# A change to a kernel

A Trainium2 kernel in Tile. Each change is traced through the code before it is run; then its result is given, and at the end why.

## The inputs

From the reference program:

~~~python
D_MODEL = 2048
BATCH = 1
SEQ = 512
DEPTH = 1
D_MIX = D_MODEL
D_RNN = D_MIX // 2
RNN_BLOCKS = 16
RNN_BLOCK = D_RNN // RNN_BLOCKS
CONV_WIDTH = 4
LRU_C = 8.0
MLA_HEADS = 8
QK_NOPE = 128
QK_ROPE = 64
V_HEAD = 128
D_ATT = MLA_HEADS * V_HEAD
Q_LORA = 512
KV_LORA = 512
ROPE_THETA = 10000.0
Q_BLOCK = 128
EPS = 1e-6
IN_SPLITS = (D_RNN, D_RNN, Q_LORA, KV_LORA, QK_ROPE, D_ATT)
D_IN = D_RNN + D_RNN + Q_LORA + KV_LORA + QK_ROPE + D_ATT
ADA_SCALE = 0.5
kernel_name = "hymba_rglru_mla_adaln_layer"
_drawn_inputs = setup_inputs
def setup_inputs(seed: int = 0) -> dict:
    key = jax.random.key(seed)
    ks = jax.random.split(key, 24)
    f32 = jnp.float32
    nrm = lambda k, shape, s: jax.random.normal(k, shape, f32) * s
    gain = lambda k, n: 1.0 + 0.02 * jax.random.normal(k, (DEPTH, n), f32)
    x = jax.random.normal(ks[0], (BATCH, SEQ, D_MODEL), f32)
    c = jax.random.normal(ks[1], (BATCH, D_MODEL), f32)
    offsets = jax.random.randint(ks[2], (BATCH, 1), 0, 1024, dtype=jnp.int32)
    positions = offsets + jnp.arange(SEQ, dtype=jnp.int32)[None, :]
    u = jax.random.uniform(ks[3], (DEPTH, D_RNN), f32, 0.9, 0.999)
    sl = u ** (1.0 / LRU_C)
    lru_lambda = jnp.log(sl) - jnp.log1p(-sl)
    return {
        "x": x,
        "c": c,
        "positions": positions,
        "w_ada": nrm(ks[4], (DEPTH, D_MODEL, 3 * D_MODEL), ADA_SCALE * D_MODEL ** -0.5),
        "b_ada": nrm(ks[5], (DEPTH, 3 * D_MODEL), 0.01),
        "w_in": nrm(ks[6], (DEPTH, D_MODEL, D_IN), D_MODEL ** -0.5),
        "conv_w": nrm(ks[7], (DEPTH, CONV_WIDTH, D_RNN), CONV_WIDTH ** -0.5),
        "conv_b": nrm(ks[8], (DEPTH, D_RNN), 0.01),
        "w_rg_a": nrm(ks[9], (DEPTH, RNN_BLOCKS, RNN_BLOCK, RNN_BLOCK), RNN_BLOCK ** -0.5),
        "b_rg_a": nrm(ks[10], (DEPTH, D_RNN), 0.01),
        "w_rg_x": nrm(ks[11], (DEPTH, RNN_BLOCKS, RNN_BLOCK, RNN_BLOCK), RNN_BLOCK ** -0.5),
        "b_rg_x": nrm(ks[12], (DEPTH, D_RNN), 0.01),
        "lru_lambda": lru_lambda,
        "q_a_norm": gain(ks[13], Q_LORA),
        "w_uq": nrm(ks[14], (DEPTH, Q_LORA, MLA_HEADS * (QK_NOPE + QK_ROPE)), Q_LORA ** -0.5),
        "kv_a_norm": gain(ks[15], KV_LORA),
        "w_ukv": nrm(ks[16], (DEPTH, KV_LORA, MLA_HEADS * (QK_NOPE + V_HEAD)), KV_LORA ** -0.5),
        "q_norm_nope": gain(ks[17], QK_NOPE),
        "q_norm_rope": gain(ks[18], QK_ROPE),
        "k_norm_nope": gain(ks[19], QK_NOPE),
        "k_norm_rope": gain(ks[20], QK_ROPE),
        "w_out": nrm(ks[21], (DEPTH, D_MIX, D_MODEL), D_MIX ** -0.5),
    }
def setup_inputs(seed=0):
    import zlib
    import numpy as np
    out = dict(_drawn_inputs(seed))
    spreads = {}
    factors = {'b_ada': 5.21,
     'conv_b': 8.0,
     'b_rg_a': 200.0,
     'b_rg_x': 64.0,
     'q_a_norm': 8.0,
     'w_uq': 3.6,
     'kv_a_norm': 8.0,
     'q_norm_nope': 8.0,
     'q_norm_rope': 8.0,
     'k_norm_nope': 8.0,
     'k_norm_rope': 8.0}
    for name, (base, spread) in spreads.items():
        noise = np.random.default_rng([zlib.crc32(name.encode()), seed]).standard_normal(out[name].shape)
        drawn = base * np.exp(spread * noise) if base else spread * noise
        out[name] = __import__('jax').numpy.asarray(drawn.astype(out[name].dtype))
    for name, factor in factors.items():
        out[name] = (out[name] * factor).astype(out[name].dtype)
    return out
~~~

## The kernel

This version passes the check below. Parts that the changes do not touch are left out, as marked.

~~~python
import itertools
import math
from contextlib import ExitStack, nullcontext
import numpy as np
import concourse.bass as bass
import concourse.bacc as bacc
import concourse.tile as tile
from concourse import mybir
from concourse.bass_utils import run_bass_kernel_spmd
F32 = mybir.dt.float32
F32R = mybir.dt.float32r
BF16 = mybir.dt.bfloat16
I32 = mybir.dt.int32
AF = mybir.ActivationFunctionType
ALU = mybir.AluOpType
AX = mybir.AxisListType
P = 128
S = 512
D = 2048
NK = D // P
NT = S // P
CHUNKS = ((0, 2), (2, 2), (4, 5), (9, 7))
EPS = 1e-6
MLA_H = 8
WIDE = (3, 2, 2)
NARROW = (6, 3, 3)
NPRE = 1
NPOST = 2
NU = 20
NS = 8
NRB = 5
GROUP = (4, 2, 1, 1)
RSTEPS = {1: 4, 2: 5, 3: 6, 4: 12, 5: 14, 6: 14, 7: 15, 8: 15}
MORDER = tuple(range(8)) + tuple(range(20, 24)) + tuple(range(16, 20)) + tuple(range(8, 16)) + tuple(range(24, 32))
TK = (7, 10, 10, 10, 10)
GSTART = 20
XSTEPS = (36, 40)
P0 = 8
SETUP = (0, 2)
WARM = (6, 0)
SQ_V = (1, 3, 5, 7)
EV_V = (2, 5, 8, 17)
NACC = 6
GRATE = 1.1
BANKS = dict(u=(0, 1, 3), f=(2,), sc=(4, 5), tp=(6,), op=(6,), tq=(7,), oa=(2, 3, 0, 1, 7, 4, 5, 6))
QUOTA = (13, 6, 5, 6, 10)
MAGIC = 12582912.0
C_BADA, C_CW, C_CB, C_BA, C_BX, C_LAM, C_QA, C_KVA, NVEC = 0, 48, 80, 88, 96, 104, 112, 116, 120
R_QN, R_KN, R_QR, R_KR, R_IF, R_ID, R_MK, NROW = 0, 128, 256, 320, 384, 416, 544, 672
TWO_PI = 2.0 * math.pi
def _cut(v, q):
    return round(v / q) * q
P1C = _cut(TWO_PI, 2.0 ** -9)
P2C = _cut(TWO_PI - P1C, 2.0 ** -21)
P3C = TWO_PI - P1C - P2C
def _mod2pi(v):
    return v - round(v / TWO_PI) * TWO_PI
C20, C8 = _mod2pi(2.0 ** 20), _mod2pi(256.0)
C20H, C8H = _cut(C20, 2.0 ** -9), _cut(C8, 2.0 ** -9)
INV_FREQ = np.array([
    1.0, 0.7498942017555237, 0.5623413324356079, 0.4216965138912201,
    0.3162277638912201, 0.23713736236095428, 0.17782793939113617, 0.1333521455526352,
    0.10000000149011612, 0.07498941570520401, 0.05623412877321243, 0.04216964915394783,
    0.03162277862429619, 0.0237137358635664, 0.017782794311642647, 0.01333521492779255,
    0.009999999776482582, 0.007498942315578461, 0.005623413249850273, 0.0042169648222625256,
    0.003162277862429619, 0.0023713738191872835, 0.0017782794311642647, 0.0013335214462131262,
    0.0010000000474974513, 0.0007498941849917173, 0.000562341301701963, 0.00042169648804701865,
    0.0003162277862429619, 0.0002371373848291114, 0.00017782794020604342, 0.0001333521504420787,
], np.float32)
def body(ctx, nc, tc, a):
    V, G, A, PE, DMA = nc.vector, nc.gpsimd, nc.scalar, nc.tensor, nc.sync
    last_tab = [None]
    def act(out, in_, func, **kw):
        return A.activation(out=out, in_=in_, func=func, **kw)
    def tab(out, in_, func, **kw):
        if last_tab[0] is None:
            i = act(out, in_, func, **kw)
        else:
            with tc.issue_after(last_tab[0]):
                i = act(out, in_, func, **kw)
        last_tab[0] = i.ins if hasattr(i, "ins") else i
        return i
    def stt(out, in0, scalar, in1, op0, op1, **kw):
        return V.scalar_tensor_tensor(out=out, in0=in0, scalar=scalar, in1=in1, op0=op0, op1=op1, **kw)
    mark = [None]
    def behind():
        return tc.issue_after(mark[0]) if mark[0] is not None else nullcontext()
    def ins_of(i):
        return i.ins if hasattr(i, "ins") else i
    def ts(o, i, s1, s2, o0, o1=None):
        if s2 is None:
            return V.tensor_scalar(out=o, in0=i, scalar1=s1, scalar2=None, op0=o0)
        return V.tensor_scalar(out=o, in0=i, scalar1=s1, scalar2=s2, op0=o0, op1=o1)
    def tt(o, x, y, op):
        return V.tensor_tensor(out=o, in0=x, in1=y, op=op)
    def split(hi, lo, src):
        act(hi, src, AF.Copy)
        return tt(lo, src, hi.bitcast(F32), ALU.subtract)
    def mm(out, lhsT, rhs, start, stop, **kw):
        return PE.matmul(out=out, lhsT=lhsT, rhs=rhs, start=start, stop=stop, **kw)
    def mm3(out, wh, wl, xh, xl, start, stop, **kw):
        mm(out, wh, xh, start, False, **kw)
        mm(out, wh, xl, False, False, **kw)
        mm(out, wl, xh, False, stop, **kw)
    def cols(i):
        return slice(i * P, (i + 1) * P)
    def mm_hi(out, wh, c0, xs, start, **kw):
        for i, (xh, xl) in enumerate(xs):
            mm(out, wh[:, cols(c0 + i)], xh, start and i == 0, False, **kw)
            mm(out, wh[:, cols(c0 + i)], xl, False, False, **kw)
    def mm_lo(out, wl, c0, xs, stop, **kw):
        for i, (xh, _) in enumerate(xs):
            last = mm(out, wl[:, cols(c0 + i)], xh, False, stop and i == len(xs) - 1, **kw)
        return last
    def mm3s(out, wh, wl, xs, start, stop):
        mm_hi(out, wh, 0, xs, start)
        mm_lo(out, wl, 0, xs, stop)
    def run(gen):
        for _ in gen:
            pass
    ctx.enter_context(tc.manual_schedule(engines={mybir.EngineType.SP}))
    cst = ctx.enter_context(tc.tile_pool(name="cst", bufs=1))
    pj = ctx.enter_context(tc.tile_pool(name="pj", bufs=1))
    big = ctx.enter_context(tc.tile_pool(name="big", bufs=1))
    psp = ctx.enter_context(tc.tile_pool(name="psp", bufs=1, space=bass.MemoryType.PSUM))
    wctx = ExitStack()
    WT = ("wraw", "whi", "wlo")
    wpool = [[wctx.enter_context(tc.tile_pool(name=t, bufs=1)) for t in WT], 2 * S, WIDE]
    p1ctx = ExitStack()
    p1 = p1ctx.enter_context(tc.tile_pool(name="p1", bufs=1))
    cyc = {}
    def banks(**kinds):
        for kind, lst in kinds.items():
            cyc[kind] = itertools.cycle(lst)
    def bank(kind, name):
        return psp.tile([P, S], F32, tag=f"b{next(cyc[kind])}", name=name)
    banks(mm=(0, 1, 2, 3, 4, 5), aux=(6, 7))
    def pjt(n, dt=F32, name=None):
        return pj.tile([P, S], dt, tag=f"pj{n}", name=name or f"pj{n}")
    def bigt(n, name, dt=F32):
        return big.tile([P, 2, S], dt, tag=f"B{n}", name=name)
    raws = itertools.cycle((None, None, None, 16, 17))
    def wtile(tag, name, dt=F32R):
        pools, n, bufs = wpool
        i = WT.index(tag)
        return pools[i].tile([P, n], dt, tag=tag, name=name, bufs=bufs[i])
    def wraw():
        n = next(raws) if wpool[1] > S and extra_raw[0] else None
        return wtile("wraw", "wraw", F32) if n is None else bigt(n, "wraw").rearrange("p k s -> p (k s)")
    extra_raw = [True]
    wlast = [None]
    def wload(src, n, after=None):
        raw = wraw()
        DMA.dma_start(out=raw[:, :n], in_=src)
        hi, lo = wtile("whi", "whi"), wtile("wlo", "wlo")
        act(hi[:, :n], raw[:, :n], AF.Copy)
        with tc.issue_after(after) if after is not None else nullcontext():
            wlast[0] = ins_of(tt(lo[:, :n], raw[:, :n], hi[:, :n].bitcast(F32), ALU.subtract))
        return hi, lo
    NB = 18
    vec = cst.tile([P, NVEC], F32, name="vec")
    row = cst.tile([P, NROW], F32, name="row")
    pos_i = cst.tile([P, NT], I32, name="pos_i")
    ident = row[:, R_ID:R_ID + P]
    ones = cst.tile([P, P], F32, name="ones")
    mhalf = cst.tile([P, 8], F32, name="mhalf")
    mod = cst.tile([P, 48], F32, name="mod")
    modh = cst.tile([P, 48], F32, name="modh")
    rl = cst.tile([P, 2, 2, NT], F32, name="rl")
    qtab = cst.tile([P, 2, NT, 64], F32, name="qtab")
    ktab = pjt(33, F32, "ktab").rearrange("p (f i c) -> p f i c", f=2, i=NT)
    sp8 = cst.tile([P, 8], F32, name="sp8")
    nsp8 = cst.tile([P, 8], F32, name="nsp8")
    kst_h = cst.tile([P, S], F32R, name="kst_h")
    kst_l = cst.tile([P, S], F32R, name="kst_l")
    ccol = p1.tile([P, NK], F32, name="ccol")
    A.dma_start(out=ccol, in_=a["ccol"])
    c4i = bigt(6, "c4i").rearrange("p k s -> p (k s)")[0:4, :S + 4]
    A.dma_start(out=c4i, in_=a["c4i"])
    c4, id4 = c4i[:, :S], c4i[:, S:]
    V.memset(ones, 1.0)
    V.memset(mhalf, -0.5)
    def rsq(out, ss, scale, n):
        G.tensor_scalar(out=out, in0=ss, scalar1=scale, scalar2=EPS, op0=ALU.mult, op1=ALU.add)
        G.tensor_tensor(out=out, in0=out, in1=mhalf[:, :n], op=ALU.pow)
    cb = p1.tile([P, 4, S], F32, name="cb")
    ch, cl = (pjt(9 + i, F32R, f"c4{n}")[0:4] for i, n in enumerate("hl"))
    sel = pjt(11, F32R, "sel")[0:4].rearrange("p (q o) -> p q o", q=4)
    junk = p1.tile([P, S], BF16, name="junk")
    V.memset(junk, 1.0)
    banks(cps=(0, 1, 2, 3), mr=(4, 5), un=(6, 4, 5, 0, 1, 2, 3), aux=(7,))
    junk_ps = bank("aux", "junk_ps")
    pe_last = [None]
    def chain(f):
        with tc.issue_after(pe_last[0]) if pe_last[0] is not None else nullcontext():
            i = f()
        pe_last[0] = ins_of(i)
        return i
    def warm(n):
        for _ in range(n):
            chain(lambda: mm(junk_ps, junk[:, :P], junk, True, True))
    xt = {}
    xn = [0]
    def xslot(name):
        n = xn[0]
        xn[0] += 1
        return pjt((36, 37, 34, 35)[n % 4], F32, name)
    def xload(k, keep=False):
        xt[k] = pjt(34 + k, F32, f"x{k}") if keep else xslot(f"x{k}")
        DMA.dma_start(out=xt[k], in_=a["x"][k])
    ttr_last = [None]
    def ttr(t, cv, j, first, last):
        with behind():
            ttr_last[0] = V.tensor_tensor_reduce(
                out=t, in0=t, in1=cv, op0=ALU.mult, op1=ALU.add, scale=1.0,
                scalar=vec[:, C_BADA + j:C_BADA + j + 1] if first else modh[:, j:j + 1],
                accum_out=(mod if last else modh)[:, j:j + 1])
    def ada(j, parts=(4,)):
        t = p1.tile([P, 4, S], F32, tag="ada", name="ada", bufs=3)
        n0 = 0
        for w in parts:
            c = slice(n0, n0 + w)
            DMA.dma_start(out=t[:, c], in_=a["ada"][j][:, n0 * S:(n0 + w) * S].rearrange("p (k s) -> p k s", k=w))
            ttr(t[:, c], cb[:, c], j, n0 == 0, n0 + w == 4)
            n0 += w
            yield
    def setup_rope():
        rt = [pjt(34 + i, F32, f"rt{i}") for i in range(2)]
        tmp = lambda nm: rt["abcde".index(nm) // 4][:, cols("abcde".index(nm) % 4)]
        posf = cst.tile([P, NT], F32, name="posf")
        V.tensor_copy(out=posf, in_=pos_i)
        ang, nn, n2, xx, kk = tmp("a"), tmp("b"), tmp("c"), tmp("d"), tmp("e")
        for i in range(NT):
            ts(ang[:, i * 32:(i + 1) * 32], row[:, R_IF:R_IF + 32], posf[:, i:i + 1], None, ALU.mult)
        def rnd(o, i, s):
            ts(o, i, s, MAGIC, ALU.mult, ALU.add)
            ts(o, o, -MAGIC, None, ALU.add)
        def fma(o, i, s, o2):
            stt(o, i, s, o2, ALU.mult, ALU.add)
        rnd(nn, ang, 1.0 / 256.0)
        fma(ang, nn, -256.0, ang)
        rnd(n2, nn, 1.0 / 4096.0)
        fma(nn, n2, -4096.0, nn)
        ts(xx, n2, C20H, None, ALU.mult)
        fma(xx, nn, C8H, xx)
        rnd(kk, xx, 1.0 / TWO_PI)
        for c in (P1C, P2C, P3C):
            fma(xx, kk, -c, xx)
        fma(xx, n2, C20 - C20H, xx)
        fma(xx, nn, C8 - C8H, xx)
        rnd(kk, ang, 1.0 / TWO_PI)
        for c in (P1C, P2C, P3C):
            fma(ang, kk, -c, ang)
        tt(xx, xx, ang, ALU.add)
        rnd(kk, xx, 1.0 / TWO_PI)
        for c in (P1C, P2C, P3C):
            fma(xx, kk, -c, xx)
        ts(xx, xx, 3.1415925, -3.1415925, ALU.min, ALU.max)
        sn, cs = nn, n2
        tab(sn, xx, AF.Sin)
        tab(cs, xx, AF.Sin, scale=0.5)
        tt(cs, cs, cs, ALU.mult)
        ts(cs, cs, -2.0, 1.0, ALU.mult, ALU.add)
        sm = (128 + 64) ** -0.5
        ts(row[:, R_QN:R_QN + P], row[:, R_QN:R_QN + P], sm, None, ALU.mult)
        ts(row[:, R_QR:R_QR + 64], row[:, R_QR:R_QR + 64], sm, None, ALU.mult)
        for t, g0 in ((qtab, R_QR), (ktab, R_KR)):
            for f, sc in enumerate((cs, sn)):
                for hf in range(2):
                    gv = row[:, g0 + 32 * hf:g0 + 32 * hf + 32].rearrange("p (o c) -> p o c", o=1)
                    tt(t[:, f, :, 32 * hf:32 * hf + 32], sc.rearrange("p (i c) -> p i c", i=NT),
                       gv.broadcast_to([P, NT, 32]), ALU.mult)
    def setup_sp():
        lam = vec[:, C_LAM:C_LAM + 8]
        tmp = lambda nm: cst.tile([P, 8], F32, name="sp" + nm)
        ab, s, y, y2, acc, rc = (tmp(x) for x in "abcdef")
        act(ab, lam, AF.Abs)
        tab(s, ab, AF.Sigmoid, scale=-1.0)
        ts(rc, s, -1.0, 2.0, ALU.mult, ALU.add)
        V.reciprocal(out=rc, in_=rc)
        tt(y, s, rc, ALU.mult)
        tt(y2, y, y, ALU.mult)
        V.memset(acc, 1.0 / 17.0)
        for kx in range(7, -1, -1):
            tt(acc, acc, y2, ALU.mult)
            ts(acc, acc, 1.0 / (2 * kx + 1), None, ALU.add)
        tt(acc, acc, y, ALU.mult)
        ts(rc, lam, -1.0, 0.0, ALU.mult, ALU.max)
        ts(rc, rc, 8.0, None, ALU.mult)
        stt(sp8, acc, 16.0, rc, ALU.mult, ALU.add)
        ts(nsp8, sp8, -1.0, None, ALU.mult)
    ss8 = p1.tile([P, 8], F32, name="ss8")
    sqj, sqv = (bigt(n, "sqj").rearrange("p k s -> p (k s)") for n in (15, 14))
    def xsq(n):
        i, j = n // 2, n % 2
        t = bigt((2, 3, 8, 9, 10, 11, 12, 13)[n], "xtok").rearrange("p k s -> p (k s)")
        DMA.dma_start(out=t, in_=a["xtok"][i][:, j * 1024:(j + 1) * 1024])
        s = ss8[:, j * 4 + i:j * 4 + i + 1]
        if n in SQ_V:
            with behind():
                V.tensor_tensor_reduce(out=sqv, in0=t, in1=t, op0=ALU.mult, op1=ALU.add, scale=1.0, scalar=0.0,
                                       accum_out=s)
        else:
            act(sqj, t, AF.Square, accum_out=s)
    hh, hl = {}, {}
    KT0 = CHUNKS[0][1]
    XR, GR, QC, KVC, GA, KR = 0, 8, 16, 20, 24, 32
    wu = [pjt(24 + i, F32, "wu") for i in range(NU // 4)]
    def wu_load(n):
        DMA.dma_start(out=wu[n], in_=a["winu"][n])
    m0 = [bigt(4 + q, "m0").rearrange("p k s -> p (k s)").rearrange("p (b f) -> p b f", b=8) for q in range(2)]
    for q in range(4):
        DMA.dma_start(out=m0[q // 2][:, 4 * (q % 2):4 * (q % 2) + 4], in_=a["ada0"][:, 4 * q:4 * q + 4])
    xt[0] = pjt(30, F32, "x0")
    DMA.dma_start(out=xt[0], in_=a["x"][0])
    wu_load(0)
    DMA.dma_start(out=vec, in_=a["vec"])
    wu_load(1)
    A.dma_start(out=ident, in_=a["row"][:, R_ID:R_ID + P])
    tab(ccol, ccol, AF.Silu)
    V.tensor_copy(out=sel, in_=id4.rearrange("p (q o) -> p q o", o=1).broadcast_to([4, 4, P]))
    tab(c4, c4, AF.Silu)
    V.tensor_copy(out=ch, in_=c4)
    tt(cl, c4, ch.bitcast(F32), ALU.subtract)
    tab(p1.tile([P, 1], F32, name="sqrt0"), ones[:, 0:1], AF.Sqrt)
    warm(WARM[0])
    mr_ps, m0_ps = bank("mr", "mr_ps"), bank("mr", "m0_ps")
    for b in range(NK):
        if b and b % 4 == 0:
            warm(WARM[1])
        chain(lambda: mm(mr_ps[0:1, 0:P], ccol[:, b:b + 1], m0[b // 8][:, b % 8], b == 0, b == NK - 1))
    mrow = pjt(12, F32, "mrow")[0:1, 0:P]
    V.tensor_copy(out=mrow, in_=mr_ps[0:1, 0:P])
    chain(lambda: mm(m0_ps[:, 0:1], mrow, ones[0:1, 0:1], True, True))
    ts(vec[:, 16:32], vec[:, 16:32], 1.0, None, ALU.add)
    tt(mod[:, 16:17], m0_ps[:, 0:1], vec[:, 16:17], ALU.add)
    xs0 = pjt(31, F32, "xs0")
    mark[0] = ins_of(ts(xs0, xt[0], mod[:, 16:17], None, ALU.mult))
    cps = [bank("cps", "cb_ps") for _ in range(4)]
    def spread(r):
        for q in range(4):
            chain(lambda: mm(cps[q], sel[:, q], r, r is ch, r is cl))
    def proj_raw(n):
        ps = bank("un", "pu")
        chain(lambda: mm(ps, wu[n // 4][:, cols(n % 4)], xs0, True, True))
        with behind():
            if n in EV_V:
                V.tensor_copy(out=slot[MORDER[n]], in_=ps)
            else:
                act(slot[MORDER[n]], ps, AF.Copy)
    slot = {m: pjt(m) for m in MORDER[:NU]}
    spread(ch)
    for n in range(NU - NRB):
# ... lines 354 to 369 left out
    vx, yx, tx, rx = (p1.tile([P, NT], F32, name=n) for n in ("vx", "yx", "tx", "rx"))
# ... lines 371 to 382 left out
    next(shift0)
    h0_ = bigt(0, "h0", F32R)
    hh[0], hl[0] = h0_[:, 0], h0_[:, 1]
    i = act(hh[0], xt[0], AF.Identity, bias=mod[:, 0:1])
# ... lines 387 to 391 left out
    rb = p1.tile([P, S], F32, tag="rb", name="rb")
    with behind():
        act(rb, rb_ps, AF.Copy)
    def make_h(k):
        if 0 < k < KT0:
            yield from ada(16 + k, (2, 2))
            yield from ada(k, (2, 2))
        x, sc, sh = xt[k], mod[:, 16 + k:17 + k], mod[:, k:k + 1]
        t = bigt(k, f"h{k}", F32R)
        hh[k], hl[k] = t[:, 0], t[:, 1]
        stt(x, x, sc, rb, ALU.mult, ALU.mult)
        act(hh[k], x, AF.Identity, bias=sh)
        stt(hl[k], x, sh, hh[k].bitcast(F32), ALU.add, ALU.subtract)
    rows = [f + k for k in range(KT0, NK) for f in (16, 0)]
    tiles, loaded, summed = [], [0], [0]
    def row_load():
        j = rows[loaded[0]]
        if j >= 16:
            xload(j - 16)
        tiles.append(p1.tile([P, 4, S], F32, tag="ada", name="ada", bufs=3))
        DMA.dma_start(out=tiles[-1], in_=a["ada"][j].rearrange("p (k s) -> p k s", k=4))
        loaded[0] += 1
    def row_sums(n):
        while summed[0] < n:
            row_load()
            mark[0] = wlast[0]
            j = rows[summed[0]]
            ttr(tiles.pop(0), cb, j, True, True)
            summed[0] += 1
            if j < 16:
                run(make_h(j))
    NCH = len(CHUNKS)
    slot.update({m: pjt(m) for m in range(33) if m not in slot})
    def evac(ci, m, ps):
        if ci == 0:
            act(slot[m], ps, AF.Copy)
        else:
            tt(slot[m], ps, slot[m], ALU.add)
    def hs(ci):
        k0, kc = CHUNKS[ci]
        return [(hh[k], hl[k]) for k in range(k0, k0 + kc)]
    def normed(m, ps):
        tt(ps, slot[m], rb, ALU.mult)
    def kept(ci, m, p, raw):
        if raw:
            normed(m, p)
        elif ci:
            act(p, slot[m], AF.Copy)
    def store(ci, m, p):
        n = MORDER.index(m)
        if ci == 2 and n < NU:
            act(slot[m], p, AF.Identity, bias=b0[:, n:n + 1])
        else:
            act(slot[m], p, AF.Copy)
    def proj_group(ci, ms, src, ks, raw=False):
        kc = len(ks)
        xs = [(hh[k], hl[k]) for k in ks]
        ps = [bank("mm", "pp") for _ in ms]
        for m, p in zip(ms, ps):
            kept(ci, m, p, raw)
        kw = dict(skip_group_check=ci > 0)
        wh, wl = wload(src, len(ms) * kc * P)
        for i, p in enumerate(ps):
            mm_hi(p, wh, i * kc, xs, not ci, **kw)
        for i, m in enumerate(ms):
            mm_lo(ps[i], wl, i * kc, xs, True, **kw)
            store(ci, m, ps[i])
    def proj_stream(ci, ms, src, ks, ahead, raw=False):
        ps = [bank("mm", "pp") for _ in ms]
        for m, p in zip(ms, ps):
            kept(ci, m, p, raw)
        kw = dict(skip_group_check=ci > 0)
        tail = [None]
        for j, k in enumerate(ks):
            if not ci:
                ahead(k)
            x, end = [(hh[k], hl[k])], j == len(ks) - 1
            for n in range(len(ms) // 4):
                wh, wl = wload(src[j, n], 4 * P, None if k else mark[0])
                q = range(4 * n, 4 * n + 4)
                for i in q:
                    with tc.issue_after(tail[0]) if end and tail[0] is not None else nullcontext():
                        mm_hi(ps[i], wh, i % 4, x, not ci and j == 0, **kw)
                    if end:
                        tail[0] = ins_of(mm_lo(ps[i], wl, i % 4, x, True, **kw))
                        store(ci, ms[i], ps[i])
                if not end:
                    for i in q:
                        mm_lo(ps[i], wl, i % 4, x, False, **kw)
            if ci:
                ahead(k)
    def proj_last(n, kind, parts):
        ps = bank(kind, "pp")
        kc = CHUNKS[LC][1]
        for k0, k1 in parts:
            wh, wl = wload(a[f"win{LC}"][n, :, k0 * P:k1 * P], (k1 - k0) * P)
            mm3s(ps, wh, wl, hs(LC)[k0:k1], k0 == 0, k1 == kc)
            if k1 == kc:
                evac(LC, MORDER[n], ps)
            yield
    def proj_kr(ci):
        k0, kc = CHUNKS[ci]
        ps = bank("mm", "pk")
        raw = wraw()
        DMA.dma_start(out=raw[:, :kc * 64], in_=a[f"wkr{ci}"])
        hl_ = wtile("whi", "wkhl")
        w3 = hl_[:, :kc * P].rearrange("p (k h c) -> p k h c", k=kc, h=2)
        r3 = raw[:, :kc * 64].rearrange("p (k c) -> p k c", k=kc)
        act(w3[:, :, 0], r3, AF.Copy)
        tt(w3[:, :, 1], r3, w3[:, :, 0].bitcast(F32), ALU.subtract)
        for i, (h, l) in enumerate(hs(ci)):
            mm(ps, hl_[:, cols(i)], h, i == 0, False)
            mm(ps, hl_[:, cols(i)], l, False, i == kc - 1)
        evac(ci, KR, ps)
    NCH = len(CHUNKS)
    LC = NCH - 1
    banks(mm=(0, 1, 2, 3, 4, 5, 6, 7), sh=(4,))
    def first_ahead(k):
        if k:
            xload(k)
            run(make_h(k))
    proj_stream(0, MORDER[NU:NU + NS], a["wins0"], (0, 1), first_ahead)
    row_sums(1)
    sh_ps = bank("sh", "sh_ps")
    mm(sh_ps[:, 0:P], mod[:, 0:1].broadcast_to([P, P]), ident, True, True)
    shrow = p1.tile([P, P], F32, name="shrow")
    act(shrow, sh_ps[:, 0:P], AF.Copy)
    b0 = p1.tile([P, NU], F32, name="b0")
    for g in range((32 - NU - NS) // 4):
        proj_group(0, MORDER[NU + NS + 4 * g:NU + NS + 4 * g + 4], a["win0"][g], (0, 1))
        row_sums(2 + g)
        if not g:
            proj_kr(0)
    def bias0():
        for n0 in range(0, NU, 8):
            n1 = min(NU, n0 + 8)
            t = bigt(13 + n0 // 8, "w0t").rearrange("p k s -> p (k s)")
            DMA.dma_start(out=t[:, :(n1 - n0) * P], in_=a["w0t"][:, n0 * P:n1 * P])
            with behind():
                for n in range(n0, n1):
                    c = cols(n - n0)
                    V.tensor_tensor_reduce(out=t[:, c], in0=t[:, c], in1=shrow, op0=ALU.mult, op1=ALU.add,
                                           scale=1.0, scalar=0.0, accum_out=b0[:, n:n + 1])
            yield
    def ahead(k):
        row_sums(RSTEPS[k])
        if k >= 5:
            next(bias, None)
    bias = bias0()
    ks = tuple(range(1, sum(CHUNKS[1])))
    proj_stream(1, MORDER[:NS], a["wins1"], ks, ahead, True)
    steps = [(MORDER[NS + 2 * g:NS + 2 * g + 2], a["win1a"][g], ks, True) for g in range((NU - NS) // 2)]
    steps += [(MORDER[NU + 2 * g:NU + 2 * g + 2], a["win1"][g], ks[1:], False) for g in range((32 - NU) // 2)]
    n0, n1 = summed[0], 12
    for g, st in enumerate(steps):
        proj_group(1, *st)
        row_sums(n0 + (n1 - n0) * (g + 1) // len(steps))
        if g == len(steps) // 2:
            proj_kr(1)
    DMA.dma_start(out=row[:, :R_ID], in_=a["row"][:, :R_ID])
    DMA.dma_start(out=row[:, R_MK:], in_=a["row"][:, R_MK:])
    DMA.dma_start(out=pos_i, in_=a["pos"])
    ks = tuple(range(CHUNKS[2][0], sum(CHUNKS[2])))
    proj_stream(2, MORDER[:NS], a["wins2"], ks, ahead)
    n0, n1 = summed[0], 2 * (NK - KT0)
    for g in range(32 - NS):
        if g == 12:
            proj_kr(2)
        proj_group(2, MORDER[NS + g:NS + g + 1], a["win2"][g], ks)
        if g < 31 - NS:
            row_sums(n0 + (n1 - n0) * (g + 1) // (31 - NS))
    p1ctx.close()
    extra_raw[0] = False
    rgctx = ExitStack()
    rg = rgctx.enter_context(tc.tile_pool(name="rg", bufs=1))
    LK0 = CHUNKS[-1][0]
    FREE = list(range(LK0)) + list(range(16, NB))
    kvt = [bigt(FREE[i], f"kvt{i}", F32R) for i in range(5)]
    XC = [FREE[5 + i] for i in range(4)]
    AL = [FREE[9 + i] for i in range(2)]
    xcn, aln = [0], [0]
    def half(tags, cnt, cache, name):
        n = cnt[0]
        cnt[0] += 1
        if n % 2 == 0:
            cache[0] = bigt(tags[(n // 2) % len(tags)], name)
        return cache[0][:, n % 2]
    xcc, alc = [None], [None]
    def tmp(name):
        return rg.tile([P, S], F32, tag="t", name=name, bufs=4)
    def rg_conv(m):
        w = lambda t: vec[:, C_CW + 8 * t + m:C_CW + 8 * t + m + 1]
        x = slot[XR + m]
        xc = half(XC, xcn, xcc, "xc")
        act(xc, x, AF.Identity, scale=w(3), bias=vec[:, C_CB + m:C_CB + m + 1])
        for s in (1, 2, 3):
            stt(xc[:, s:S], x[:, 0:S - s], w(3 - s), xc[:, s:S], ALU.mult, ALU.add)
        xs = rg.tile([P, 2, S], F32R, tag="xs", name="xs", bufs=2)
        xh, xl = xs[:, 0], xs[:, 1]
        split(xh, xl, xc)
        raw = rg.tile([P, 256], F32, tag="graw", name="graw", bufs=2)
        DMA.dma_start(out=raw, in_=a["wrg"][m])
        gh = rg.tile([P, 256], F32R, tag="gh", name="gh", bufs=2)
        gl = rg.tile([P, 256], F32R, tag="gl", name="gl", bufs=2)
        split(gh, gl, raw)
        pr = bank("aux", "pr")
        mm3(pr, gh[:, 0:P], gl[:, 0:P], xh, xl, True, True)
        pi = bank("aux", "pi")
        mm3(pi, gh[:, P:2 * P], gl[:, P:2 * P], xh, xl, True, True)
        tab(x, pr, AF.Sigmoid, bias=vec[:, C_BA + m:C_BA + m + 1])
        ig = tmp("ig")
        tab(ig, pi, AF.Sigmoid, bias=vec[:, C_BX + m:C_BX + m + 1])
        tt(xc, ig, xc, ALU.mult)
        return xc
    def rg_decay(m):
        r = slot[XR + m]
        al = half(AL, aln, alc, "al")
        tab(al, r, AF.Exp, scale=nsp8[:, m:m + 1])
        tab(r, r, AF.Tanh, scale=sp8[:, m:m + 1])
        a2 = tmp("a2")
        act(a2, al, AF.Square)
        stt(r, a2, 1.0, r, ALU.add, ALU.mult)
        return al
    def rg_scan(m, xc, al):
        r = slot[XR + m]
        tt(xc, r, xc, ALU.mult)
        V.tensor_tensor_scan(out=r, data0=al, data1=xc, initial=0.0, op0=ALU.mult, op1=ALU.add)
    def lat_stat(sq0, j, src):
        if j == 0:
            act(sq0, src, AF.Square)
            return
        sq = tmp("lsq")
        act(sq, src, AF.Square)
        tt(sq0, sq0, sq, ALU.add)
        if j == 3:
            ps = bank("aux", "lps")
            for i in range(NT):
                mm(ps[:, i:i + 1], sq0[:, i * P:(i + 1) * P], ones[:, 0:1], True, True)
            return ps
    def lat_fin(ps, which):
        ss = cst.tile([P, NT], F32, name=f"ls{which}")
        V.tensor_copy(out=ss, in_=ps[:, 0:NT])
        rsq(rl[:, which, 0, :], ss, 1.0 / 512.0, NT)
        tt(rl[:, which, 1, :], rl[:, which, 0, :], rl[:, which, 0, :], ALU.mult)
    def lat_split(hi, lo, src, gcol):
        act(hi, src, AF.Copy, scale=vec[:, gcol:gcol + 1])
        stt(lo, src, vec[:, gcol:gcol + 1], hi.bitcast(F32), ALU.mult, ALU.subtract)
    kvh, kvl, qh, ql = {}, {}, {}, {}
    kvh[0], kvl[0] = kvt[0][:, 0], kvt[0][:, 1]
    kvl[1], kvl[2], kvl[3] = kvt[1][:, 0], kvt[1][:, 1], kvt[2][:, 0]
    qh[0], ql[0] = kvt[2][:, 1], kvt[3][:, 0]
    ql[1], ql[2], ql[3] = kvt[3][:, 1], kvt[4][:, 0], kvt[4][:, 1]
    def latent(m, base, which, hi, lo, gcol, cache=[None]):
        j = m - base
        if j == 0:
            cache[0] = rg.tile([P, S], F32, tag="lacc", name="lacc")
        lps = lat_stat(cache[0], j, slot[m])
        if j:
            hi[j] = pjt(m - 1, F32R, f"lat{m}")
        lat_split(hi[j], lo[j], slot[m], gcol + j)
        if j == 3:
            lat_fin(lps, which)
    def do_kr():
        tp = bank("aux", "krt")
        for i in range(NT):
            PE.transpose(tp[:, i * P:(i + 1) * P], slot[KR][:, i * P:(i + 1) * P], ident)
        t4 = tmp("kr4")
        act(t4, tp, AF.Copy)
        v4 = t4.rearrange("p (i h c) -> p i h c", i=NT, h=2)
        k_ = tmp("k_")
        k3 = k_[:, 0:256].rearrange("p (i c) -> p i c", i=NT)
        tt(k3, v4[:, :, 0], v4[:, :, 1], ALU.add)
        q3 = k_[:, 256:512].rearrange("p (i c) -> p i c", i=NT)
        act(q3, k3, AF.Square)
        sk = cst.tile([P, NT], F32, name="sk")
        V.tensor_reduce(out=sk, in_=q3, axis=AX.X, op=ALU.add)
        rsq(sk, sk, 1.0 / 64.0, NT)
        tt(k3, k3, sk.rearrange("p (i o) -> p i o", o=1).broadcast_to([P, NT, 64]), ALU.mult)
        ab = tmp("kab")
        A_ = ab[:, 0:256].rearrange("p (i c) -> p i c", i=NT)
        B_ = ab[:, 256:512].rearrange("p (i c) -> p i c", i=NT)
        tt(A_, k3, ktab[:, 0], ALU.mult)
        tt(B_, k3, ktab[:, 1], ALU.mult)
        tt(k3[:, :, 0:32], A_[:, :, 0:32], B_[:, :, 32:64], ALU.subtract)
        tt(k3[:, :, 32:64], B_[:, :, 0:32], A_[:, :, 32:64], ALU.add)
        e = tmp("ke").rearrange("p (i d c) -> p i d c", i=NT, d=2)
        for d in range(2):
            V.tensor_copy(out=e[:, :, d], in_=k3)
        tp = bank("aux", "ktp")
        for i in range(NT):
            PE.transpose(tp[:, i * P:(i + 1) * P], e[:, i].rearrange("p d c -> p (d c)"), ident)
        act(kst_h, tp, AF.Copy)
        tt(kst_l, tp, kst_h.bitcast(F32), ALU.subtract)
    yh, yl = {}, {}
    def fin_gr(m):
        yt = tmp("yt")
        tt(yt, slot[XR + m], slot[GR + m], ALU.mult)
        yh[m] = pjt(XR + m, F32R, f"yh{m}")
        yl[m] = pjt(GR + m, F32R, f"yl{m}")
        split(yh[m], yl[m], yt)
    banks(mm=(0, 1, 2, 3), aux=(4, 5, 6, 7))
    xcs, als = {}, {}
    for n, m in enumerate(MORDER[:24]):
        run(proj_last(n, "mm", ((0, 7),)))
        if n == SETUP[0]:
            setup_rope()
        if n == SETUP[1]:
            setup_sp()
        if n == 16:
            proj_kr(LC)
            do_kr()
        if n in (19, 23):
            for m in range(n - 19, n - 15):
                tab(slot[GR + m], slot[GR + m], AF.Silu)
            for m in range(n - 19, n - 15):
                fin_gr(m)
        if n in (4, 5):
            for t in (2 * n - 8, 2 * n - 7):
                xcs[t] = rg_conv(t)
        if n == 6:
            for t in range(4):
                als[t] = rg_decay(t)
        if n in (7, 12):
            for t in range(4):
                t += 4 * (n > 7)
                tab(slot[XR + t], slot[XR + t], AF.Sqrt)
        for n0, t0 in ((7, 0), (15, 4)):
            if n0 <= n < n0 + 4:
                t = t0 + n - n0
                with tc.issue_after(wlast[0]):
                    rg_scan(t, xcs[t], als[t])
        if n in (9, 10):
            for t in (2 * n - 14, 2 * n - 13):
                xcs[t] = rg_conv(t)
        if n == 11:
            for t in range(4, 8):
                als[t] = rg_decay(t)
        if KVC <= m < KVC + 4:
            latent(m, KVC, 0, kvh, kvl, C_KVA)
        if QC <= m < QC + 4:
            latent(m, QC, 1, qh, ql, C_QA)
    rgctx.close()
    wctx.close()
    wpool[:] = [[ctx.enter_context(tc.tile_pool(name=t + "n", bufs=1)) for t in WT], S, NARROW]
    p3ctx = ExitStack()
    p3 = p3ctx.enter_context(tc.tile_pool(name="p3", bufs=1))
    mask = p3.tile([P, S], F32, name="mask")
    V.memset(mask[:, :S - P], 0.0)
    act(mask[:, S - P:], row[:, R_MK:], AF.Copy)
    HT = FREE[5:]
    banks(**BANKS)
    KT, QT = HT[0:3], HT[3:6]
    grp = {}
    def produce(g):
        kT = [bigt(KT[(2 * g + d) % 3], "kT", F32R) for d in range(2)]
        vt4 = [pjt(35 + (2 * g + d) % 3, F32, "vt").rearrange("p (i c) -> p i c", i=NT) for d in range(2)]
        qT = [bigt(QT[(2 * g + d) % 3], "qT", F32R) for d in range(2)]
        qp = [p3.tile([P, S], F32R, tag=f"qp{(2 * g + d) % 3}", name="qp") for d in range(2)]
        grp[g] = (kT, qT, qp, vt4)
        def unit(name, n, xh, xl, fin):
            held = {}
            def piece(pb, u, ks, kn, ph):
                k = ks[kn]
                if k not in held:
                    held[k] = wload(a[name][g][:, k * n:(k + 1) * n], n)
                wh, wl = held[k]
                for i in range(2):
                    o, t = pb[i][:, :n], cols(2 * u + i)
                    if ph:
                        mm(o, xh[k][:, t], wl[:, :n], False, kn == 3)
                    else:
                        mm(o, xh[k][:, t], wh[:, :n], kn == 0, False)
                        mm(o, xl[k][:, t], wh[:, :n], False, False)
                if ph and u == 0 and kn < 2:
                    del held[k]
            for u in range(2):
                pb = [bank("u", "u" + name) for _ in range(2)]
                ks = (0, 1, 2, 3) if u == 0 else (3, 2, 1, 0)
                first = g == 0 and u == 0 and name == "wq"
                for kn, ph in ((0, 0), (1, 0), (0, 1), (1, 1)) if first else ((0, 0), (0, 1), (1, 0), (1, 1)):
                    piece(pb, u, ks, kn, ph)
                yield
                for kn in (2, 3):
                    for ph in range(2):
                        piece(pb, u, ks, kn, ph)
                for f in fin(pb, u):
                    next(f, None)
                    pipe.append(f)
                    prods.append(f)
                yield
        def nope(pb, u, which, grow, dst):
            kt = p3.tile([P, S], F32, tag="kt", name="kt", bufs=2)
            s = p3.tile([P, 4], F32, tag="hs", name="hs", bufs=2)
            for i in range(2):
                act(kt[:, i * 256:(i + 1) * 256], pb[i][:, 0:256], AF.Copy)
            for q in range(4):
                jk = p3.tile([P, P], BF16, tag="jk", name="jk")
                act(jk, kt[:, q * P:(q + 1) * P], AF.Square, accum_out=s[:, q:q + 1])
            s3 = s.rearrange("p (i h) -> p i h", h=2)
            rb_ = lambda f: rl[:, which, f, 2 * u:2 * u + 2].rearrange("p (i o) -> p i o", o=1).broadcast_to([P, 2, 2])
            tt(s3, s3, rb_(1), ALU.mult)
            rsq(s, s, 1.0 / P, 4)
            tt(s3, s3, rb_(0), ALU.mult)
            yield
            for q in range(4):
                c = slice(q * P, (q + 1) * P)
                stt(kt[:, c], kt[:, c], s[:, q:q + 1], row[:, grow:grow + P], ALU.mult, ALU.mult)
            tp = bank("tq", "tq")
            for d in range(2):
                for i2 in range(2):
                    q = 2 * i2 + d
                    PE.transpose(tp[:, d * 256 + i2 * P:d * 256 + (i2 + 1) * P], kt[:, q * P:(q + 1) * P], ident)
            for d in range(2):
# ... lines 805 to 808 left out
        def val(pb, u):
            for i in range(2):
                for d in range(2):
                    c0 = 256 + d * P
                    act(vt4[d][:, 2 * u + i], pb[i][:, c0:c0 + P], AF.Copy, scale=rl[:, 0, 0, 2 * u + i:2 * u + i + 1])
            yield
        def qrope(pb, u):
            if u == 0:
                qs.append(p3.tile([P, S], F32, tag="qs", name="qs"))
            for i in range(2):
                act(qs[0][:, cols(2 * u + i)], pb[i][:, 256:384], AF.Copy)
            yield
        qs = []
        def qpe():
            o = p3.tile([P, S], F32, tag="qb", name="qo")
            act(o, qs[0], AF.Square)
            s = p3.tile([P, 8], F32, tag="hs8", name="hs8")
# ... lines 826 to 834 left out
            B_ = p3.tile([P, S], F32, tag="qa", name="qB")
# ... lines 836 to 846 left out
            H = (slice(0, 64), slice(64, P))
# ... lines 848 to 851 left out
        def qfin(pb, u):
            fs = [qrope(pb, u), nope(pb, u, 1, R_QN, qT)]
            return fs + [qpe()] if u else fs
        yield from unit("wq", 384, qh, ql, qfin)
        yield from unit("wkv", 512, kvh, kvl, lambda pb, u: [nope(pb, u, 0, R_KN, kT), val(pb, u)])
    def attend(g):
        kT, qT, qp, vt4 = grp[g]
        for hd in range(2):
            h = 2 * g + hd
            PT = p3.tile([P, NT, S], F32, tag="PT", name="PT")
            def block(i):
# ... lines 863 to 870 left out
                nm = p3.tile([P, 1], F32, tag="nm", name="nm", bufs=4)
                sm = p3.tile([P, 1], F32, tag="sm", name="sm", bufs=4)
                V.tensor_tensor_reduce(out=sp[:, :n], in0=sp[:, :n], in1=mask[:, S - n:], op0=ALU.add, op1=ALU.min,
                                       scale=-1.0, scalar=3e38, accum_out=nm)
                pr = p3.tile([P, S], F32, tag="pr", name="pr", bufs=2)
# ... lines 876 to 885 left out
            def pv():
# ... lines 887 to 890 left out
                yt = p3.tile([P, S], F32, tag="yt", name="yt")
                assert GA + h in silued
                tt(yt, op, slot[GA + h], ALU.mult)
                yh[8 + h] = pjt(GA + h, F32R, f"yh{8 + h}")
                yl[8 + h] = pjt(YS[h], F32R, f"yl{8 + h}")
                (tab if h == MLA_H - 1 else act)(yh[8 + h], yt, AF.Copy)
                tt(yl[8 + h], yt, yh[8 + h].bitcast(F32), ALU.subtract)
# ... lines 898 to 907 left out
    YS = [QC + 3, KVC + 3, KR, 33, 34, KVC, KVC + 1, KVC + 2]
    ops = {}
    HV = [slice(0, S // 2), slice(S // 2, S)]
# ... lines 911 to 929 left out
    AT = list(range(LK0, 16))
    def load_c():
        for i in range(2):
            t = bigt(AT[5 + i], f"cbo{i}")
            DMA.dma_start(out=t, in_=a["c"][2 * i:2 * i + 2].rearrange("(o k) s -> o k s", o=1).broadcast_to([P, 2, S]))
            cb2.append(t)
    silued, half, half3 = set(), set(), set()
    order = list(range(NACC, NACC + 4)) + list(range(NACC)) + list(range(NACC + 4, 16))
    ring = [lambda n=n: bigt(n, "ada") for n in AT[NACC // 2:5]]
    ring.append(lambda: p3.tile([P, 2, S], F32, tag="ada3", name="ada"))
    gq, loaded, gated = [], [0], [0]
    def gload():
        j, hf = 32 + order[loaded[0] // 2], loaded[0] % 2
        t = ring[loaded[0] % len(ring)]()
        A.dma_start(out=t, in_=a["ada"][j][:, hf * 1024:(hf + 1) * 1024].rearrange("p (k s) -> p k s", k=2))
        gq.append(t)
        loaded[0] += 1
    def gate():
        j, hf = 32 + order[gated[0] // 2], gated[0] % 2
        ttr(gq.pop(0), cb2[hf], j, hf == 0, hf == 1)
        gated[0] += 1
    def gates(n):
        ready, freed = len(gq), gated[0]
        while loaded[0] < min(32, freed + len(ring)):
            gload()
        while ready and gated[0] < n:
            with tc.issue_after(wlast[0]):
                gate()
            ready -= 1
    XRT = FREE[0:5] + [KT[0], KT[1], QT[0]]
    xo, nload = {}, [0]
    def oload():
        n = nload[0]
        mp = order[2 * n] // 2
        nload[0] += 1
        xo[mp] = bigt(XRT[n], "xo")
        for d in range(2):
            DMA.dma_start(out=xo[mp][:, d], in_=a["x"][2 * mp + d])
    def paced():
        st = 0
        for n, _ in enumerate(fillers()):
            if n >= GSTART:
                gates(int(st * GRATE))
                st += 1
            if n in XSTEPS:
                oload()
            yield
    def fillers():
# ... lines 978 to 987 left out
        at = None
        for m in range(NACC):
# ... lines 990 to 997 left out
            if m % 2 == 0:
                at = bigt(AT[m // 2], "acc")
            acc[m] = at[:, m % 2]
            act(acc[m], ops[m], AF.Copy)
# ... lines 1002 to 1020 left out
    def advance():
        for g_ in list(pipe):
            try:
                next(g_)
            except StopIteration:
                pipe.remove(g_)
# ... lines 1027 to 1055 left out
    def ofin(m, ps):
        r = xo[m // 2][:, m % 2]
        for i, t in enumerate(HV if m == order[-1] else [slice(0, S)]):
            stt(r[:, t], (ps if m != order[-1] else ops[m, i])[:, t], mod[:, 32 + m:33 + m], r[:, t], ALU.mult, ALU.add)
            A.dma_start(out=a["out"][m][:, t], in_=r[:, t])
# ... lines 1061 to 1083 left out
def _layout(x, c, positions, w_ada, b_ada, w_in, conv_w, conv_b, w_rg_a, b_rg_a, w_rg_x, b_rg_x, lru_lambda,
# ... lines 1085 to 1087 left out
    d = {}
    d["x"] = con(x[0].T).reshape(NK, P, S)
    d["xtok"] = con(x[0]).reshape(NT, P, D)
    d["c"] = con(c).reshape(4, S)
    d["c4i"] = np.concatenate([d["c"], np.eye(4, dtype=f)], axis=1)
    d["ccol"] = con(c.reshape(NK, P).T)
    d["ada0"] = con(w_ada[0].reshape(NK, P, 3, D)[:, :, 1, :P].transpose(1, 0, 2))
    d["pos"] = con(positions[0].reshape(NT, P).T)
    d["ada"] = con(w_ada[0].T).reshape(48, P, D)
    w = w_in[0]
    cols = np.concatenate([w[:, 0:2048], w[:, 2048:2560], w[:, 2560:3072], w[:, 3136:4160]], axis=1)
    c4 = cols.reshape(NK, P, 32, P)
    c4 = c4[:, :, list(MORDER)]
    def groups(k0, k1, n0, n1, G):
        t = c4[k0:k1, :, n0:n1].reshape(k1 - k0, P, (n1 - n0) // G, G, P)
        return con(t.transpose(2, 1, 3, 0, 4)).reshape((n1 - n0) // G, P, G * (k1 - k0) * P)
    def pieces(k0, k1, n0, n1):
        return con(c4[k0:k1, :, n0:n1].reshape(k1 - k0, P, (n1 - n0) // 4, 4 * P).transpose(0, 2, 1, 3))
# ... lines 1106 to 1115 left out
    d["win2"] = groups(k0, k1, NS, 32, 1)
    d["win3"] = groups(CHUNKS[3][0], NK, 0, 32, 1)
    kr4 = w[:, 3072:3136].reshape(NK, P, 64)
    for ci, (k0, kc) in enumerate(CHUNKS):
        d[f"wkr{ci}"] = con(kr4[k0:k0 + kc].transpose(1, 0, 2)).reshape(P, kc * 64)
# ... lines 1121 to 1149 left out
def kernel(**inputs):
    arrays = _layout(**{k: np.asarray(v) for k, v in inputs.items()})
    nc = bacc.Bacc("TRN2", target_bir_lowering=False, num_devices=1, dynamic_dma_scratch_size=1024)
    a = {k: nc.dram_tensor("in_" + k, v.shape, mybir.dt.from_np(v.dtype), kind="ExternalInput").ap()
         for k, v in arrays.items()}
    a["out"] = nc.dram_tensor("out", (16, P, S), F32, kind="ExternalOutput").ap()
    with tile.TileContext(nc, schedule_with_timeline_sim=True) as tc:
        with ExitStack() as ctx:
            body(ctx, nc, tc, a)
    r = run_bass_kernel_spmd(nc, [{"in_" + k: v for k, v in arrays.items()}], core_ids=[0])
    o = np.asarray(r.results[0]["out"]).reshape(D, S)
    return np.ascontiguousarray(o.T).reshape(1, S, D)
~~~

## The check

Each version is built for the chip and then run in the instruction-level simulator with its race detector on. The run must end, and the outputs must be finite and agree with the reference within bounds. A version can fail by a data race, a semaphore race, a deadlock, NaN or inf, wrong values, a read of memory that it has not written, or a refusal by the build. The simulator fills memory that was never written with NaN and refuses most reads of bytes that still belong to an earlier tile. Tile gives a tile its slot at its first write; tiles of one tag take their slots in the order in which the code first writes them, while other ready work may be reordered; a deadlock over slots is found when the kernel is built.

## Change 1, to the kernel above

~~~diff
--- before.py
+++ after.py
@@ -36,7 +36,7 @@
 GSTART = 20
 XSTEPS = (36, 40)
 P0 = 8
-SETUP = (0, 2)
+SETUP = (2, 6)
 WARM = (6, 0)
 SQ_V = (1, 3, 5, 7)
 EV_V = (2, 5, 8, 17)
@@ -225,7 +225,7 @@
             n0 += w
             yield
     def setup_rope():
-        rt = [pjt(34 + i, F32, f"rt{i}") for i in range(2)]
+        rt = [bigt(NK - 1, "rt")[:, i] for i in range(2)]
         tmp = lambda nm: rt["abcde".index(nm) // 4][:, cols("abcde".index(nm) % 4)]
         posf = cst.tile([P, NT], F32, name="posf")
         V.tensor_copy(out=posf, in_=pos_i)
@@ -557,6 +557,10 @@
     for g in range(32 - NS):
         if g == 12:
             proj_kr(2)
+        if g == SETUP[0]:
+            setup_sp()
+        if g == SETUP[1]:
+            setup_rope()
         proj_group(2, MORDER[NS + g:NS + g + 1], a["win2"][g], ks)
         if g < 31 - NS:
             row_sums(n0 + (n1 - n0) * (g + 1) // (31 - NS))
@@ -693,10 +697,6 @@
     xcs, als = {}, {}
     for n, m in enumerate(MORDER[:24]):
         run(proj_last(n, "mm", ((0, 7),)))
-        if n == SETUP[0]:
-            setup_rope()
-        if n == SETUP[1]:
-            setup_sp()
         if n == 16:
             proj_kr(LC)
             do_kr()
~~~

### Trace

1. The diff by hunk. (a) `SETUP` goes from (0, 2) to (2, 6). (b) In `setup_rope`, the scratch `rt` moves from pj tags 34 and 35 to `[bigt(NK - 1, "rt")[:, i] for i in range(2)]`, which is big tag B15. (c) In the chunk 2 loop, `setup_sp()` runs at g == 2 and `setup_rope()` at g == 6, each before `proj_group`. (d) Both calls leave the last-chunk loop.

2. Are the inputs of the moved calls written by then? `setup_sp` reads `vec[:, C_LAM:...]`, which one early DMA fills; the later `ts` on `vec[:, 16:32]` touches other columns. `setup_rope` reads `pos_i` and `row[:, R_IF:...]`, `R_QN`, `R_QR`, `R_KR`. The DMAs `row[:, :R_ID]` and `pos_i` come before `proj_stream(2, ...)`, so they precede g = 6 in code order. Columns 0 to 415 cover all of those reads. Tile derives the waits, so this is covered.

3. Are the outputs free to be written early? `qtab`, `sp8` and `nsp8` are cst tiles. `ktab` is `pjt(33, ...)`. `slot` covers m in 0..32, `xslot` uses tags 34 to 37, and `YS` takes 33 only near the end. No new tile competes for tag 33. The scaling of `row[:, R_QN:...]` still happens once, with no reload after it.

4. Who else holds B15 near g = 6? `sqj` is early. `bias0` uses `bigt(13 + n0 // 8, "w0t")`, so n0 = 16 gives B15. In stream 2 the `ahead` calls are k = 4 (no bias), 5 (B13), 6 (B14), 7 (B15) and 8 (exhausted). The last `w0t` is therefore read by its `tensor_tensor_reduce` before the group loop.
   `h15` is the later user. `summed` is 12 after chunk 1 and 15 after the stream (`RSTEPS[8]`). Targets are 15 + 13*(g+1)//23: g = 0 gives 15, g = 6 gives 18, g = 21 gives 27, g = 22 gives 28. Row index 27 is k = 15, f = 0, so `make_h(15)` runs at g = 22. Between `w0t` and `h15`, B15 has a real gap, and the choice of tag fits in time.

5. How many tiles does the new line make? `bigt` does `return big.tile([P, 2, S], dt, tag=f"B{n}", name=name)`, and the call stands inside the comprehension, so it runs once for i = 0 and again for i = 1. The results are half 0 of tile T0 and half 1 of tile T1. Both carry tag B15, and the pool is `tile_pool(name="big", bufs=1)`. One slot serves two tiles.

6. Do T0 and T1 live at once? `tmp` maps "abcde".index // 4: a, b, c, d go to rt[0] = T0 and e goes to rt[1] = T1. So `ang`, `nn`, `n2`, `xx` lie in T0 and `kk` in T1.
   - First write of T0: `ts(ang[:, 0:32], ...)`, which takes the B15 slot.
   - `rnd(nn, ...)`, `fma(ang, ...)`, `rnd(n2, ...)`, `fma(nn, ...)`, and the two writes of `xx` all use T0.
   - First write of T1: `rnd(kk, xx, 1.0 / TWO_PI)`, which reads T0 and needs the B15 slot.
   - Next: `fma(xx, kk, -c, xx)`, which reads T1 and writes T0. Later come `tab(sn, xx, AF.Sin)` and the `tt` reads of `cs` and `sn`, all in T0.

7. Can T0 give up the slot before `kk` is written? Its slot is free only after all its accesses. `fma(xx, kk, ...)` is one of those, and it depends on the first write of `kk`. That write waits for the slot, the slot waits for T0's release, and the release waits for that `fma`. The cycle is independent of timing. Reordering cannot break it, because `xx` depends on `kk` as data. The disjoint halves do not help, since a slot is given to a whole tile of 2*S floats. The old form used tags pj34 and pj35, two slots, and had no such cycle.

8. Remaining places, briefly. The removed block carried no explicit wait. The `tab` chain only gains Sigmoid and Sin earlier in code order, with edges to previous instructions. No new tag appears, so space does not grow. Operands are in SBUF on the Vector and Scalar engines, as the memories allow. `proj_kr(LC)` and `do_kr` at n == 16 still follow the table writes.

9. Weighing: B15's timing against `w0t` and `h15` holds, and so do the inputs. The two tiles in one slot are certain on every schedule and are met when slots are assigned, while the kernel is built. The forecast is a slot deadlock at the first write of `kk`.

Verdict before the run: it deadlocks (chance of passing: 3 in 100).

### Result

The version deadlocked.

~~~text
DeadlockException: Deadlock detected!
Tile rt_1474 (needed by I-1489, InstTensorScalarPtr from kernel.py::93) is waiting for a slot of tag 'B15' of pool 'big' (bufs=1); all of that tag's slots are held by rt_1473.
Tile ada_4649 (needed by I-4650, InstDMACopy from kernel.py::944) is waiting for a slot of tag 'B12' of pool 'big' (bufs=1); all of that tag's slots are held by h12_1727.
Tile ada_4651 (needed by I-4652, InstDMACopy from kernel.py::944) is waiting for a slot of tag 'B13' of pool 'big' (bufs=1); all of that tag's slots are held by h13_1811.
Tile whi_2101 (needed by I-2103, InstActivation from kernel.py::74) is waiting for a slot of tag 'whi' (without tag= or offset=, a tile's tag is its name) of pool 'whi' (bufs=2); all of that tag's slots are held by whi_2043, whi_2072.
Tile wraw_2237 (needed by I-2238, InstDMACopy from kernel.py::154) is waiting for a slot of tag 'wraw' (without tag= or offset=, a tile's tag is its name) of pool 'wraw' (bufs=3); all of that tag's slots are held by wraw_2099, wraw_2128, wraw_2157.
If the tiles on a line above must be live at the same time, raise bufs= for their tag or give some of them another tag.
  line 1156, in kernel: with tile.TileContext(nc, schedule_with_timeline_sim=True) as tc:
~~~

## Trying a fix

Steps 5 to 7 found this fault. In the message, rt_1473 is T0, holding the single B15 slot, and rt_1474 is T1, needed by I-1489, the first `kk` write. A repair must supply both halves from one `bigt` call; the ada, whi and wraw waits follow.

~~~diff
--- before.py
+++ after.py
@@ -226,5 +226,6 @@
             yield
     def setup_rope():
-        rt = [bigt(NK - 1, "rt")[:, i] for i in range(2)]
+        rtt = bigt(NK - 1, "rt")
+        rt = [rtt[:, i] for i in range(2)]
         tmp = lambda nm: rt["abcde".index(nm) // 4][:, cols("abcde".index(nm) % 4)]
         posf = cst.tile([P, NT], F32, name="posf")
~~~

One tile now holds `ang`, `nn`, `n2`, `xx` in half 0 and `kk` in half 1, so writing `kk` asks for no second slot. The third `w0t` precedes it on B15 and `h15` follows at g = 22, with neither needing the scratch to stay live. Space does not grow. Left-out lines with another B15 use remain a small risk, as does a fault hidden behind this deadlock. Chance of passing: 92 in 100.

The patched version passed the check.

The run confirms that one tile for both halves ends the deadlock; the ada, whi and wraw waits went with it, and no hidden fault appeared. The patched version was not run on a chip. The patch cures the fault for the check and gives up no part of the change: both calls stay in the chunk 2 loop and the scratch stays on B15. The printed code shows no other place to mend. One `bigt` call is not the only repair, as the try's "must" has it: a separate tag with a free slot for the tile of `kk` would end the cycle too.

## Why change 1 failed

The deciding rule is that a tile keeps its slot until its last access, and a later tile of the same tag gets a slot only when one is free. With `bufs=1`, two such tiles cannot be live together, whichever halves of them are used. The message states the remedy: more `bufs=` or another tag. Before the change, tags pj34 and pj35 gave the two scratch tiles a slot each.

On a chip. The build stops while the instructions are being ordered, so no program exists and nothing reaches a chip.

On a chip. The build stops while the instructions are being ordered, so no program exists and nothing reaches a chip.

The trace in hindsight. The forecast was right, and steps 5 to 7 decided it. Recounted, the row targets of 15, 18, 27 and 28 at g = 0, 6, 21 and 22 hold, and so do the B13, B14 and B15 uses of `bias0` at k = 5, 6 and 7. The patched version keeps the moved calls and tag B15, so its pass settles the questions of steps 2 to 4 about inputs, early outputs and other users of B15, as far as the check sees. The trace named no second fault, and none appeared.

To carry over. When scratch moves to another tag, count how many times the allocating call runs, comprehensions included, and compare the tiles that must be live together with that tag's `bufs`. Slices of separate calls are separate tiles, and two tiles of one tag that must be live together need two slots.
